# A change to a kernel

A Trainium2 kernel in raw Bass. Each change is traced through the code before it is run; then its result is given, and at the end why.

## The inputs

From the reference program:

~~~python
D_MODEL = 2048
BATCH = 1
SEQ = 256
DEPTH = 1
MIX_WIDTH = D_MODEL
DIFF_WIDTH = MIX_WIDTH // 2
MLA_WIDTH = MIX_WIDTH - DIFF_WIDTH
DH_DIFF = 64
DV_DIFF = 2 * DH_DIFF
H_DIFF = DIFF_WIDTH // DV_DIFF
QK_NOPE = 128
QK_ROPE = 64
QK_HEAD = QK_NOPE + QK_ROPE
V_MLA = 128
H_MLA = MLA_WIDTH // V_MLA
Q_LORA = 512
KV_LORA = 256
ROPE_THETA = 10000.0
D_FF = ((8 * D_MODEL + 3 * 256 - 1) // (3 * 256)) * 256
REL_BUCKETS = 32
REL_MAX_DIST = 128
Q_BLOCK = 128
EPS = 1e-6
Q_DIFF_COLS = H_DIFF * 2 * DH_DIFF
K_DIFF_COLS = H_DIFF * 2 * DH_DIFF
V_DIFF_COLS = H_DIFF * DV_DIFF
IN_COLS = Q_DIFF_COLS + K_DIFF_COLS + V_DIFF_COLS + Q_LORA + KV_LORA + QK_ROPE
MIX_WIDTH_2 = D_MODEL
GROUP_WIDTH = MIX_WIDTH_2 // 4
HEAD_DIM = 128
N_HEADS_PER_MIXER = GROUP_WIDTH // HEAD_DIM
CHUNK = 128
SHORT_CONV = 3
CONFORMER_CONV = 31
POOL_WINDOWS = (2, 4, 8, 16)
POOL_GROUP = GROUP_WIDTH // len(POOL_WINDOWS)
D_FF_2 = ((8 * D_MODEL // 3 + 255) // 256) * 256
PLE_DIM = 256
def setup_inputs(seed=0):
    out = dict(first_inputs(seed))
    for name, value in second_inputs(seed + 1).items():
        if name != "x":
            out[name + "_2"] = value
    return out
def setup_inputs(seed=0):
    import zlib
    import numpy as np
    out = dict(_drawn_inputs(seed))
    spreads = {}
    factors = {'g_norm1': 8.0,
     'g_q_diff': 8.0,
     'g_k_diff': 8.0,
     'lambda_vecs': 8.0,
     'g_subln': 24.021,
     'g_q_a': 8.0,
     'g_kv_a': 8.0,
     'g_q_mla': 8.0,
     'g_k_mla': 8.0,
     'g_norm2': 7.48,
     'sgu_ln_g_2': 49.6,
     'sgu_ln_b_2': 200.0,
     'sgu_b_2': 37.192,
     'cf_conv_b_2': 86.373,
     'cf_ln_g_2': 200.0,
     'cf_ln_b_2': 200.0,
     'norm_ple_g_2': 200.0,
     'norm_mix_g_2': 5.242,
     'pool_w_2': 3.689,
     'pool_scale_2': 8.0,
     'norm_ffn_g_2': 8.0,
     'p_2': 8.0,
     'w_ple_gate_2': 8.0,
     'w_ple_proj_2': 8.0}
    for name, (base, spread) in spreads.items():
        noise = np.random.default_rng([zlib.crc32(name.encode()), seed]).standard_normal(out[name].shape)
        drawn = base * np.exp(spread * noise) if base else spread * noise
        out[name] = __import__('jax').numpy.asarray(drawn.astype(out[name].dtype))
    for name, factor in factors.items():
        out[name] = (out[name] * factor).astype(out[name].dtype)
    return out
~~~

## The kernel

This version passes the check below. Parts that the changes do not touch are left out, as marked.

~~~python
import math
from contextlib import ExitStack
import concourse.bass as bass
import numpy as np
from concourse import mybir
F32 = mybir.dt.float32
F32R = mybir.dt.float32r
I32 = mybir.dt.int32
ALU = mybir.AluOpType
ACT = mybir.ActivationFunctionType
AX = mybir.AxisListType
P = 128
S = 256
TT = S // P
D = 2048
KT = D // P
NW = 512
PK = 2
UP = KT // PK
DFF = 5632
FFN_STEPS = DFF // NW
RAW, SPLIT = 6, 3
HEADS = 8
# ... lines 24 to 30 left out
EIGHTHS = 8
# ... lines 32 to 43 left out
AHEAD = SPLIT
GELU_C = math.sqrt(2.0 / math.pi)
CONF_TAPS, SHORT_TAPS = 31, 3
# ... lines 47 to 61 left out
def pool_matrices():
    s, t = np.arange(S)[:, None], np.arange(S)[None, :]
    out = []
    for w in POOL_WINDOWS:
        inside = ((s <= t) & (s > t - w)).astype(np.float64)
# ... lines 67 to 75 stand in the diff
        n += size
# ... lines 77 to 93 stand in the diff
LAT_TAIL = 832 - NW
def in1_piece(p):
    if p < UP * IN1_WOVEN:
        return p % IN1_WOVEN, p // IN1_WOVEN
    return p // UP, p % UP
def in1_end(r):
    return 1 + max(p for p in range(8 * UP) if in1_piece(p)[0] == r)
def in1_width(p):
# ... lines 102 to 108 stand in the diff
OUT2_PIECES = [(u, j) for first, end in ((0, 4), (4, 6), (6, 8)) for u in (0, 1) for j in range(first, end)] + \
# ... lines 110 to 117 stand in the diff
    return 4 + b % (3 if b < AUX["mix1"] else 4)
def aux_before(b):
    return next((k for k in range(b - 1, -1, -1) if aux_bank(k) == aux_bank(b)), None)
def build(nc, io):
    with ExitStack() as ctx:
        def sem(name):
            return ctx.enter_context(nc.semaphore(name))
        base = 16512
        def at(name, kb, shape, dt=F32):
            return nc.alloc_sbuf_tensor_at(name, shape, dt, offset=base + int(kb * 1024))
# ... lines 128 to 132 left out
        fm_hi = at("fm_hi", 68, [P, KT, S], F32R)
        fm_lo = at("fm_lo", 84, [P, KT, S], F32R)
        fm_t = at("fm_t", 84, [P, KT, S])
        gate = at("gate", 100, [P, D])
# ... lines 137 to 142 left out
        col_a, col_b, col_c = columns[:, 0:P], columns[:, P:P + 75], columns[:, 2 * P:2 * P + 4 * CONF_TAPS]
# ... lines 144 to 149 left out
        gain2 = at("gain2", 110.8125, [P, KT])
        shift2 = at("shift2", 110.875, [P, KT])
        unit_gain = at("unit_gain", 110.9375, [P, KT])
# ... lines 153 to 167 left out
        gate2 = at("gate2", 114, [P, D])
# ... lines 169 to 191 left out
        gate2_bias = at("gate2_bias", 122, [P, D])
# ... lines 193 to 199 left out
        mix_hi = at("mix_hi", 114, [P, KT, S], F32R)
        mix_lo = at("mix_lo", 162, [P, KT, S], F32R)
        z = at("z", 130, [P, TT, 4096])
        part = at("part", 16, [P, 2, 4, S])
# ... lines 204 to 212 left out
        bn = at("bn", 106, [P, 8, 6])
        mean_var = at("mean_var", 106.25, [P, 8, 2])
# ... lines 215 to 224 stand in the diff
        ps = ctx.enter_context(nc.psum_tensor("ps", [P, 8, NW], F32))
        raw_landed = [sem(f"raw_landed{i}") for i in range(RAW)]
        hi_ready, lo_ready, pieces_used = sem("hi_ready"), sem("lo_ready"), sem("pieces_used")
        ada_landed = [sem(f"ada_landed{i}") for i in range(ADA)]
        ada_used, rows_ready, c_ready, ada_folded = sem("ada_used"), sem("rows_ready"), sem("c_ready"), sem("ada_folded")
        gated, h1_ready, lo_dve = sem("gated"), sem("h1_ready"), sem("lo_dve")
        unit_read, down_read = sem("unit_read"), sem("down_read")
        aux_filled, aux_drained = sem("aux_filled"), sem("aux_drained")
        stage_hi, stage_lo = sem("stage_hi"), sem("stage_lo")
        small_landed, x_landed, consts_ready = sem("small_landed"), sem("x_landed"), sem("consts_ready")
        gate_landed, bias_row_landed = [sem(f"gate_landed{i}") for i in range(ADA)], sem("bias_row_landed")
# ... lines 236 to 248 left out
        bias_used = sem("bias_used")
        tanh_done, hidden_ready, hidden_turned = sem("tanh_done"), sem("hidden_ready"), sem("hidden_turned")
        hid_hi_ready, hid_lo_ready = sem("hid_hi_ready"), sem("hid_lo_ready")
        out_landed = sem("out_landed")
        y_ready, sub_ready, sub_squared = sem("y_ready"), sem("sub_ready"), sem("sub_squared")
        pool_step, silu_step = sem("pool_step"), sem("silu_step")
        x_ready, x_cols, x_squared = sem("x_ready"), sem("x_cols"), sem("x_squared")
        block2_landed, sgu_masked, p_landed, final_landed = sem("block2_landed"), sem("sgu_masked"), sem("p_landed"), sem("final_landed")
        conf_ready, conf_padded, conf_centred = sem("conf_ready"), sem("conf_padded"), sem("conf_centred")
        sq_ready, conf_y, conf_silu = sem("sq_ready"), sem("conf_y"), sem("conf_silu")
        gelu_in, gelu_tanh, v_ready, su_ready = sem("gelu_in"), sem("gelu_tanh"), sem("v_ready"), sem("su_ready")
        short_ready, pooled_ready = sem("short_ready"), sem("pooled_ready")
# ... lines 261 to 266 stand in the diff
                for n, u in enumerate(order):
                    for j in range(UP):
                        p = FIRST[name] + n * UP + j
                        if name == "in2" and (n, j) == (0, RAW):
                            sp.wait_ge(x_cols, 4)
                            for dst, key in ((sgu_g, "sgu_ln_g_2"), (sgu_b, "sgu_ln_b_2")):
                                sp.dma_start(dst[:, :], bass.AP(io[key].tensor, 0, [[0, P], [1, NW]])).then_inc(block2_landed, 16)
                            sp.dma_start(sgu_rows[:, :, :], io["sgu_w_2"].rearrange("h t s -> t h s")).then_inc(block2_landed, 16)
                            sp.dma_start(pool_w[:, :, :], io["pool_w_2"].rearrange("g c d -> c g d")).then_inc(block2_landed, 16)
                            sp.dma_start(pool_m[:, :, :, :], io["pool_m"].rearrange("(t p) w s -> p t w s", p=P)).then_inc(block2_landed, 16)
                        piece(p, p % RAW, view, j, u)
            units("in2", io["w_in_2"], IN2_ORDER)
            for n, (u, j) in enumerate(OUT2_PIECES):
                p = FIRST["out2"] + n
# ... lines 281 to 293 stand in the diff
                sp.wait_ge(ready, n)
                sp.dma_start(out[:, t, h * 1024:(h + 1) * 1024], result[:, t, h * 1024:(h + 1) * 1024]).then_inc(out_landed, 16)
            sp.wait_ge(out_landed, 2 * TT * 16)
        def sp_ffn(sp, piece, name, g_view, u_view, d_view, between=None):
            f = FIRST[name]
            for m in range(2 * UP):
                if m == RAW and between:
                    between()
                piece(f + m, (f + m) % RAW, (g_view, u_view)[m // UP], m % UP, 0)
            with sp.Fori(0, FFN_STEPS - 1) as i:
                for m in range(24):
                    p = i * 24 + f + 16 + m
                    slot = (f + 16 + m) % RAW
                    if m < 16:
                        piece(p, slot, (g_view, u_view)[m // UP], m % UP, i + 1)
                    else:
                        d = m - 16
                        piece(p, slot, d_view, i * 2 + d % 2, d // 2)
            for d in range(8):
                p = f + 16 + 24 * (FFN_STEPS - 1) + d
                piece(p, p % RAW, d_view, (FFN_STEPS - 1) * 2 + d % 2, d // 2)
# ... lines 315 to 321 left out
        def _(sp):
            def piece(p, slot, view, j, u, width=NW):
                if not isinstance(p, int) or p >= RAW:
                    sp.wait_ge(pieces_used, p - RAW + 1)
                sp.dma_start(raw[:, slot, :, 0:width], weight_tile(view, u, j, width)).then_inc(raw_landed[slot], 16)
# ... lines 327 to 363 left out
            for h in range(HEADS):
                ada(ADA_FIRST[G_GATE] + 2 * h)
                ada(ADA_FIRST[G_GATE] + 2 * h + 1)
                if h + 2 < HEADS:
                    sp.wait_ge(bias_used, h + 1)
                    bias_load(h + 2)
            for k in range(HEADS + GATE2_RING):
                gate2_load(k)
# ... lines 372 to 384 stand in the diff
            f, o = FIRST["in2"], FIRST["out2"]
            following = [f + AHEAD + LATE]
            def his(end):
                splits(following[0], end)
                following[0] = end
            def squares_last(u):
                cols = slice(u * NW, (u + 1) * NW)
# ... lines 392 to 437 left out
            for k in range(2):
                act.wait_ge(aux_filled, AUX["pool_w"] + k + 1)
                for e in range(2):
                    g = 2 * k + e
                    last = act.activation(mix_part(3)[:, g, :], ps[:, aux_bank(AUX["pool_w"] + k), e * S:(e + 1) * S], ACT.Copy,
                                          scale=col_b[:, 48 + g:49 + g])
# ... lines 444 to 455 left out
            for k in range(2):
                act.wait_ge(aux_filled, AUX["su"] + k + 1)
                act.activation(mix_part(0)[:, 2 * k:2 * k + 2, :].rearrange("p k t -> p (k t)"), ps[:, aux_bank(AUX["su"] + k), :], ACT.Copy,
                               scale=0.5).then_inc(part_hi, 1)
# ... lines 460 to 466 left out
            act.activation(mix_part(1), part[:, 0, :, :], ACT.Copy).then_inc(part_hi, 1)
            his(o + 11)
            act.wait_ge(conf_y, 1)
            for b in range(4):
                last = act.activation(part[:, 1, b, :], conv[:, b, :], ACT.Tanh, scale=col_half[:, b:b + 1], bias=col_half[:, 4 + b:5 + b])
            last.then_inc(conf_silu, 1)
            his(o + 13)
            act.wait_ge(part_ready, 2)
# ... lines 475 to 486 stand in the diff
                    act.wait_ge(rstd_ready, 5)
                if u >= 2:
# ... lines 489 to 491 left out
                for t in range(TT):
                    if u == 3 and t == 0:
                        act.wait_ge(first_tile, 2)
                    elif u == 3:
                        act.wait_ge(pieces_used, PIECES)
# ... lines 497 to 503 left out
        def act_ffn(env, name, done, operand_while):
            act, split, splits, split_body = env
# ... lines 506 to 523 left out
            first = f + 2 * UP + AHEAD
# ... lines 525 to 531 left out
            hidden_hi(i + done + 1)
            gate_tanh(i, i * 24 + f + 24)
            split_body(i, first, 24, range(8, 20))
            hidden_hi(i + done + 2, last_hi, 0)
# ... lines 536 to 542 stand in the diff
        def _(act):
            def split(p, slot, hi_slot, rounds, width=NW):
                act.wait_ge(raw_landed[slot], rounds)
                if not isinstance(p, int) or p >= SPLIT:
                    act.wait_ge(pieces_used, p - SPLIT + 1)
                act.activation(w_hi[:, hi_slot, :, 0:width], raw[:, slot, :, 0:width], ACT.Copy).then_inc(hi_ready, 1)
            def splits(a, b, width=NW):
                for p in range(a, min(b, PIECES)):
                    split(p, p % RAW, p % SPLIT, 16 * (p // RAW + 1), width)
            def split_body(i, a, body, which):
                for m in which:
                    p = a + m
# ... lines 555 to 562 stand in the diff
                            last = act.activation(dst[:, kt, :], src, ACT.Copy, scale=scale)
                        else:
                            last = act.activation(dst[:, kt, :], src, ACT.Identity, scale=scale, bias=shift[:, kt:kt + 1])
                    last.then_inc(stage_hi, 1)
            def squares_x(before, u):
                act.wait_ge(x_cols, before + u + 1)
                cols = slice(u * NW, (u + 1) * NW)
# ... lines 570 to 572 left out
            def operand_while(p, unit_pieces, before, bank, gain, late=True, ahead=0):
                if not ahead:
                    splits(p + AHEAD, p + 2 * unit_pieces + AHEAD)
                for u in range(4):
                    squares_x(before, u)
                    following = p + (2 + u) * unit_pieces + AHEAD
                    if ahead and u == 0:
                        splits(following, following + 1)
                    if ahead and u == 3:
                        splits(p + 4 * unit_pieces + AHEAD + LATE, p + 4 * unit_pieces + AHEAD + LATE + ahead)
                    operand_hi(fm_hi, gain, 2 * u + 2, bank, 2 * u)
                    if u < 2:
                        splits(following + (ahead if u == 0 else 0), following + unit_pieces)
                    if u == 2 and late:
                        splits(p + 4 * unit_pieces + AHEAD, p + 4 * unit_pieces + AHEAD + LATE)
            def scale_second(q):
                act.activation(y[:, 0, q * NW:(q + 1) * NW], x[:, 0, q * NW:(q + 1) * NW], ACT.Copy,
                               scale=rstd[:, 0:1]).then_inc(y_scaled, 1)
# ... lines 591 to 719 left out
            for u in range(4):
                if u < 3:
                    splits(82 + 8 * u + AHEAD, 90 + 8 * u + AHEAD)
                cols = slice(u * NW, (u + 1) * NW)
                for t in range(TT):
# ... lines 725 to 738 stand in the diff
            rests(FIRST["in2"] + AHEAD, LO_MIX)
            pool.wait_ge(block2_landed, 5 * 16)
            pool.affine_select(out=sgu_rows[:, :, :], in_=sgu_rows[:, :, :], compare_op=ALU.is_ge, fill=0.0, base=0,
                               pattern=[[0, 4], [-1, P]], channel_multiplier=1).then_inc(sgu_masked, 1)
            pool.wait_ge(part_hi, 5)
# ... lines 744 to 755 stand in the diff
                half, steps = ROPE // 2, [0]
                def stepped(ins):
# ... lines 758 to 791 left out
            def rest(p, slot, hi_slot, width=NW):
                pool.wait_ge(hi_ready, p + 1)
                pool.tensor_tensor(w_lo[:, slot, :, 0:width], raw[:, slot, :, 0:width], w_hi[:, hi_slot, :, 0:width],
                                   ALU.subtract).then_inc(lo_ready, 1)
            def rests(a, b, width=NW):
                for p in range(a, min(b, PIECES)):
                    rest(p, p % RAW, p % SPLIT, width)
# ... lines 799 to 803 left out
            def ada(n):
# ... lines 805 to 808 left out
                pool.dma_start(ada_raw[:, n % ADA, :], io["w_ada"][n]).then_inc(ada_landed[n % ADA], 16)
# ... lines 810 to 813 left out
            pool.memset(unit_gain[:, :], 1.0).then_inc(consts_ready, 1)
            pool.wait_ge(pool_step, 1)
            pool.affine_select(out=ident[:, :], in_=ident[:, :], compare_op=ALU.not_equal, fill=1.0, base=0,
                               pattern=[[-1, P]], channel_multiplier=1).then_inc(consts_ready, 1)
# ... lines 818 to 823 stand in the diff
            dve, link, aux, rsqrt = env["dve"], env["link"], env["aux"], env["rsqrt"]
            mean_to_rstd, x_norm, operand_lo, copy_unit = env["mean_to_rstd"], env["x_norm"], env["operand_lo"], env["copy_unit"]
            f, o, lows = FIRST["in2"], FIRST["out2"], env["lows"]
# ... lines 827 to 971 left out
            conf = part[:, 1, :, :].rearrange("p k t -> p (k t)")
# ... lines 973 to 977 left out
            dve.scalar_tensor_tensor(mix_lo[:, 8:12, :].rearrange("p k t -> p (k t)"), conf, 0.5,
                                     mix_hi[:, 8:12, :].rearrange("p k t -> p (k t)"), ALU.mult, ALU.subtract).then_inc(part_lo, 1)
            for u in range(4):
# ... lines 981 to 990 stand in the diff
                if u:
# ... lines 992 to 1011 stand in the diff
                for t in range(TT):
                    e = emb_t[:, u % 2, t, :]
                    dve.wait_ge(emb_tanh, TT * u + t + 1)
                    link(dve.scalar_tensor_tensor(e, e, 1.0, emb[:, t, cols], ALU.add, ALU.mult))
                    if t == TT - 1:
                        dve.sem_inc(unit_read, 1)
                    dve.tensor_tensor(x[:, t, cols], x[:, t, cols], e, ALU.add).then_inc(x_cols, 1)
# ... lines 1019 to 1036 left out
        def dve_ffn(env, name, done, next_gain):
# ... lines 1038 to 1056 left out
            def add_down(m, d, end, pair=lambda d: 4 + 2 * (d % 2)):
                dve.wait_ge(pieces_used, end)
                cols = slice(d * NW, (d + 1) * NW)
                if not done:
                    for t in range(TT):
                        product = ps[:, pair(d) + t, :]
# ... lines 1063 to 1078 left out
            for d in range(4):
                add_down(i * 4 + 4 * done + d, d, i * 24 + f + 34 + 2 * d)
                if d == 1:
                    hidden_lo(i + done + 2, last_hi, last_lo, 0)
            f += 16 + 24 * (FFN_STEPS - 1)
            for d in range(4):
                m = 4 * (done + FFN_STEPS - 1) + d
# ... lines 1086 to 1093 stand in the diff
        @block.vector
        def _(dve):
            counts = {"step": 0, "aux": 0, "stage": OPERANDS["cq"], "low": LO_MIX}
            def link(ins):
                counts["step"] += 1
                ins.then_inc(step, 1)
                dve.wait_ge(step, counts["step"])
# ... lines 1101 to 1117 left out
            def norm_x():
                dve.wait_ge(sumsq_act, 5)
                link(dve.tensor_reduce(ssq[:, 0:2], x_sq.rearrange("p (t u) -> p t u", t=TT), AX.X, ALU.add))
                mean_to_rstd(2, D)
                dve.sem_inc(rstd_ready, 1)
                for q in range(4):
                    dve.tensor_scalar(y[:, 1, q * NW:(q + 1) * NW], x[:, 1, q * NW:(q + 1) * NW], rstd[:, 1:2], None,
                                      ALU.mult).then_inc(y_ready, 1)
# ... lines 1126 to 1133 left out
            def operand_lo(hi, lo, gain, banks, start=0):
                for k in range(start, banks):
                    bank = aux()
                    counts["stage"] += 1
                    dve.wait_ge(stage_hi, counts["stage"])
                    for kt in (2 * k, 2 * k + 1):
                        last = dve.scalar_tensor_tensor(lo[:, kt, :], bank[:, kt % 2 * S:(kt % 2 + 1) * S], gain[:, kt:kt + 1],
                                                        hi[:, kt, :], ALU.mult, ALU.subtract)
                    last.then_inc(stage_lo, 1)
                    dve.wait_ge(stage_lo, counts["stage"])
                    dve.sem_inc(aux_drained, 1)
            def h2_lo(k):
                bank = aux()
                counts["stage"] += 1
                dve.wait_ge(stage_hi, counts["stage"])
                if k >= 4:
                    dve.wait_ge(stage_lo, counts["stage"] - 4)
                for kt in (2 * k, 2 * k + 1):
                    last = dve.tensor_scalar(stage[:, k % 4, kt % 2 * S:(kt % 2 + 1) * S], bank[:, kt % 2 * S:(kt % 2 + 1) * S],
                                             gain2[:, kt:kt + 1], shift2[:, kt:kt + 1], ALU.mult, ALU.add)
                link(last)
                dve.sem_inc(aux_drained, 1)
                dve.tensor_tensor(fm_lo[:, 2 * k:2 * k + 2, :].rearrange("p k t -> p (k t)"), stage[:, k % 4, :],
                                  fm_hi[:, 2 * k:2 * k + 2, :].rearrange("p k t -> p (k t)"), ALU.subtract).then_inc(stage_lo, 1)
            def rest(p):
                slot, width = p % RAW, in1_width(p) if p < FIRST["q_b"] else NW
                dve.wait_ge(hi_ready, p + 1)
                dve.tensor_tensor(w_lo[:, slot, :, 0:width], raw[:, slot, :, 0:width], w_hi[:, p % SPLIT, :, 0:width],
                                  ALU.subtract).then_inc(lo_dve, 1)
# ... lines 1163 to 1171 left out
            def lows(end):
                for p in range(counts["low"], end):
                    rest(p)
                counts["low"] = max(counts["low"], end)
                if end == LO_POOL:
                    counts["low"] = LO_PLE
# ... lines 1178 to 1389 left out
            for s in range(2 * HEADS + 2):
# ... lines 1391 to 1410 left out
                if s in (13, 14):
                    t = s - 13
                    v = y[:, t, 0:1024].rearrange("p (h d) -> p h d", d=VW)
# ... lines 1414 to 1429 stand in the diff
                        gate2_piece(HEADS + k // 3)
# ... lines 1431 to 1436 stand in the diff
                        if t == 0:
                            dve.wait_ge(first_tile, 1)
                        else:
                            dve.wait_ge(pieces_used, end)
                        dve.tensor_tensor(evac2[:, t, :], ps[:, 2 * ((15 + u) % 2) + t, :], gate[:, cols], ALU.mult).then_inc(last_gated, 1)
                        dve.wait_ge(last_gated, t + 1)
                        dve.tensor_tensor(x[:, t, cols], x[:, t, cols], evac2[:, t, :], ALU.add).then_inc(x_ready, 1)
                    dve.wait_ge(x_ready, 5)
                    dve.sem_inc(unit_read, 1)
                    continue
                dve.wait_ge(pieces_used, end)
                for t in range(TT):
                    last = dve.tensor_tensor(evac2[:, t, :], ps[:, 2 * ((15 + u) % 2) + t, :], gate[:, u * NW:(u + 1) * NW], ALU.mult)
                last.then_inc(unit_read, 1)
                dve.wait_ge(unit_read, 16 + u)
                for t in range(TT):
# ... lines 1453 to 1472 stand in the diff
            pe, fill, turn_tiles, turn_y, product, unit, unit_by_tiles = (env[k] for k in ("pe", "fill", "turn_tiles", "turn_y", "product", "unit", "unit_by_tiles"))
            f = FIRST["in2"]
            def z_unit(n, part=None):
                if n == 0:
# ... lines 1477 to 1485 stand in the diff
                return lambda kt, t: tile[:, t, kt * P:(kt + 1) * P]
            def column_sums(tile):
# ... lines 1488 to 1490 left out
                last.then_inc(aux_filled, 1)
# ... lines 1492 to 1525 left out
            for t in range(TT):
# ... lines 1527 to 1530 left out
                last.then_inc(aux_filled, 1)
# ... lines 1532 to 1534 left out
            turn_tiles(2, token_tiles(work[:, 0, :].rearrange("p (t n) -> p t n", t=TT)))
            pe.wait_ge(su_ready, 1)
            turn_tiles(2, token_tiles(work[:, 1, :].rearrange("p (t n) -> p t n", t=TT)))
# ... lines 1538 to 1544 stand in the diff
            out_part(0, 2, range(4, 8))
            pe.wait_ge(unit_read, N_OUT1 + 8)
            turn_tiles(2, token_tiles(z[:, :, 1536:2048]))
# ... lines 1548 to 1556 left out
            env["turn_x"](4, 0)
            out_part(2, 18, range(4, 16))
# ... lines 1559 to 1591 stand in the diff
                pe.wait_ge(hidden_ready, n)
                for k in range(4):
# ... lines 1594 to 1597 left out
            def down(m, p, like, ds=range(4)):
                for d in ds:
                    pe.wait_ge(down_read, LEAD + m + d - 1)
# ... lines 1601 to 1622 left out
            pe.wait_ge(hid_lo_ready, done + FFN_STEPS)
            for d in range(4):
                if d >= 2:
                    pe.wait_ge(down_read, LEAD + m + d - 1)
                    env["turn_x"](8 if done else 0, d - 2)
# ... lines 1628 to 1635 stand in the diff
            def fill():
                b = counts["aux"]
                counts["aux"] += 1
# ... lines 1639 to 1642 left out
            def turn_tiles(banks, src, start=0):
                for k in range(start, banks):
                    bank = fill()
                    for e in range(2):
                        for t in range(TT):
                            last = pe.transpose(bank[:, e * S + t * P:e * S + (t + 1) * P], src(2 * k + e, t), ident[:, :])
                    last.then_inc(aux_filled, 1)
            def turn_y(n, start=0, banks=8):
                def src(kt, t):
                    if t == 0 and kt % 4 == 0:
                        pe.wait_ge(y_scaled, 4 * (n - 1) + kt // 4 + 1)
                        pe.wait_ge(y_ready, 4 * (n - 1) + kt // 4 + 1)
                    return y[:, t, kt * P:(kt + 1) * P]
                turn_tiles(banks, src, start)
            def product(hi, lo, kts, p, banks, width=NW, like=None, operand_after=None, mixers=False, part=None, tiles=range(TT)):
                like = p if like is None else like
                for kt in part or range(kts):
                    piece = like + kt // PK
# ... lines 1661 to 1663 left out
                    if kt % PK == 0:
                        if operand_after is not None:
                            pe.wait_ge(stage_lo, operand_after + kt // 2 + 1)
                        by_dve, count = low_count(piece)
# ... lines 1668 to 1676 left out
            def unit(r, hi, lo, kts, p, width=NW, operand_after=None, mixers=False, part=None):
                if r >= 2 and (part is None or part.start == 0):
                    pe.wait_ge(unit_read, r - 1)
                product(hi, lo, kts, p, (ps[:, 2 * (r % 2), :], ps[:, 2 * (r % 2) + 1, :]), width, None, operand_after, mixers, part)
            def unit_by_tiles(r, hi, lo, p, late):
                early = KT - PK * late
                unit(r, hi, lo, KT, p, part=range(0, early))
                banks = (ps[:, 2 * (r % 2), :], ps[:, 2 * (r % 2) + 1, :])
                product(hi, lo, KT, p, banks, part=range(early, KT), tiles=(0,)).then_inc(first_tile, 1)
                product(hi, lo, KT, p, banks, part=range(early, KT), tiles=(1,))
            def ada(n):
# ... lines 1688 to 1699 left out
                for q in range(4):
                    kt = 4 * m + q if group < EIGHTHS else m
# ... lines 1702 to 1711 left out
            def turn_columns(group):
                pe.wait_ge(rows_ready, group + 1)
                bank = fill()
                rows = mod_rows[:, group % 4, :] if group < G_SHIFT2 else half_rows[:, group - G_SHIFT2, :]
# ... lines 1716 to 1724 stand in the diff
                for q in range(4):
                    bank = fill()
                    pe.matmul(bank, ones[32 * q:32 * q + 1, :], row[32 * q:32 * q + 1, :], start=True, stop=True)\
                      .then_inc(aux_filled, 1)
            def turn_x(before, u):
# ... lines 1730 to 1733 left out
            def in1(p):
                r, j = in1_piece(p)
                bank, width = IN1_BANKS[r], in1_width(p)
                product(fm_hi, fm_lo, KT, p - j, (ps[:, bank, :], ps[:, bank + 1, :]), width, operand_after=OPERANDS["h1"],
                        part=range(PK * j, PK * j + PK))
# ... lines 1739 to 1879 left out
            for u in range(4):
                if u == 3:
                    unit_by_tiles(15 + u, fm_hi, fm_lo, FIRST["out1"] + UP * u, SPLIT)
                    continue
# ... lines 1884 to 1890 stand in the diff
WEIGHTS = ("w_in", "w_q_b", "w_kv_b", "w_out", "w_gate", "w_up", "w_down", "w_in_2", "w_out_2", "w_gate_2", "w_up_2", "w_down_2",
           "w_ple_proj_2", "w_ple_gate_2")
# ... lines 1893 to 1899 left out
    for first, end, part in ADA_GROUPS:
# ... lines 1901 to 1940 left out
    arrays, io, given = {}, {}, {}
# ... lines 1942 to 1949 left out
        io[name] = nc.dram_tensor(f"in_{name}", a.shape, F32, kind="ExternalInput").ap()
# ... lines 1951 to 1954 left out
~~~

## The check

Each version is built for the chip and then run in the instruction-level simulator with its race detector on. The run must end, and the outputs must be finite and agree with the reference within bounds. A version can fail by a data race, a semaphore race, a deadlock, NaN or inf, wrong values, a read of memory that it has not written, or a refusal by the build. The simulator fills memory that was never written with NaN and refuses most reads of bytes that still belong to an earlier tile.

## Change 1, to the kernel above

~~~diff
--- before.py
+++ after.py
@@ -67,9 +67,9 @@
         out.append(inside / np.minimum(t + 1, w) - (s == t))
     return np.stack(out, axis=1).astype(np.float32)
 def stages():
-    sizes = (("in1", 8 * UP), ("q_b", 3 * 2), ("kv_b", 4), ("out1", 4 * UP),
+    sizes = (("in1", 8 * UP), ("q_b", 3 * 2), ("kv_b", 4), ("out1", 4 * UP), ("ple_p", 4),
              ("ffn1", FFN_STEPS * (2 * UP + 4 * 2)), ("in2", 8 * UP), ("out2", 4 * UP),
-             ("ffn2", FFN_STEPS * (2 * UP + 4 * 2)), ("ple_p", 4), ("ple_g", 4 * UP))
+             ("ffn2", FFN_STEPS * (2 * UP + 4 * 2)), ("ple_g", 4 * UP))
     first, n = {}, 0
     for name, size in sizes:
         first[name] = n
@@ -77,17 +77,16 @@
     return first, n
 FIRST, PIECES = stages()
 LO_DVE = FIRST["ffn1"] + UP
-LO_MIX, LO_POOL, LO_PLE = FIRST["in2"] + 6, FIRST["ffn2"] + UP, FIRST["ple_p"]
+LO_MIX, LO_POOL, LO_PLE = FIRST["in2"] + 6, FIRST["ffn2"] + UP, FIRST["ple_g"] + 6
+LOW_RANGES = ((FIRST["ple_p"], True), (FIRST["ffn1"], False), (LO_DVE, True), (LO_MIX, False), (LO_POOL, True), (LO_PLE, False),
+              (PIECES, True))
 def low_count(p):
-    if p < LO_DVE:
-        return True, p + 1
-    if p < LO_MIX:
-        return False, p + 1 - LO_DVE
-    if p < LO_POOL:
-        return True, LO_DVE + p + 1 - LO_MIX
-    if p < LO_PLE:
-        return False, LO_MIX - LO_DVE + p + 1 - LO_POOL
-    return True, LO_DVE + LO_POOL - LO_MIX + p + 1 - LO_PLE
+    start, counts = 0, {True: 0, False: 0}
+    for end, by_dve in LOW_RANGES:
+        if p < end:
+            return by_dve, counts[by_dve] + p + 1 - start
+        counts[by_dve] += end - start
+        start = end
 IN1_ORDER = (6, 7, 0, 1, 2, 3, 4, 5)
 IN1_WOVEN = 3
 IN1_BANKS = (0, 2, 4, 2, 0, 2, 0, 2)
@@ -102,7 +101,8 @@
     return LAT_TAIL if in1_piece(p)[0] == 1 else NW
 IN2_ORDER = (5, 6, 7, 0, 1, 2, 4, 3)
 N_SMALL = 3
-N_OUT1, N_OUT2 = 19, 31
+N_OUT1, N_OUT2 = 23, 35
+N_PLE = 19
 MIX_ORDER = (3, 0, 1, 2)
 LATE, LATE_TILES = 1, 4
 MIX_TILES = [4 * g + k for g in MIX_ORDER for k in range(4)]
@@ -110,8 +110,8 @@
     [(u, j) for u in (2, 3) for j in range(UP)]
 OUT2_ENDS = (14, 16, 24, 32)
 LEAD = 4
-AUX = {"cols": (2, 9, 10, 11, 12, 13, 14, 15, 19, 20), "cq": 16, "ckv": 18, "mix1": 21, "gate": 29, "h2": 33, "gate2": 41, "in2": 45, "conf": 53, "pool": 56, "pool_w": 58, "su": 64, "ffn2": 70, "p": 78, "ple": 79}
-OPERANDS = {"h1": 0, "cq": 8, "ckv": 10, "mix1": 11, "h2": 19}
+AUX = {"cols": (2, 9, 10, 11, 12, 13, 14, 15, 19, 20), "cq": 16, "ckv": 18, "mix1": 21, "gate": 29, "p": 33, "gate2": (34, 35, 40, 41), "h2": (36, 37, 38, 39, 42, 43, 44, 45), "in2": 46, "conf": 54, "pool": 57, "pool_w": 59, "su": 65, "ffn2": 71, "ple": 79}
+OPERANDS = {"h1": 0, "cq": 8, "ckv": 10, "mix1": 11, "p": 19, "h2": 20, "in2": 28, "ffn2": 36, "ple": 44}
 def aux_bank(b):
     if b in AUX["cols"][:EIGHTHS]:
         return 6
@@ -215,10 +215,12 @@
         pool_m = at("pool_m", 197, [P, TT, 4, S])
         sgu_wt = at("sgu_wt", 186.75, [P, 4, P])
         pool_w = at("pool_w", 205, [P, 4, P])
-        p_rows = at("p_rows", 198, [P, TT, S])
-        p_hi = at("p_hi", 200, [P, 2, S], F32R)
-        p_lo = at("p_lo", 202, [P, 2, S], F32R)
-        emb = at("emb", 130, [P, TT, D])
+        p_rows = at("p_rows", 201, [P, TT, S])
+        p_hi = at("p_hi", 203, [P, 2, S], F32R)
+        p_lo = at("p_lo", 205, [P, 2, S], F32R)
+        emb_first = at("emb_first", 162, [P, TT, D])
+        emb = at("emb", 178, [P, TT, D])
+        emb_kept = nc.dram_tensor("emb_kept", (P, TT, D), F32, kind="Internal").ap()
         emb_t = at("emb_t", 146, [P, 2, TT, NW])
         final_g = at("final_g", 100, [P, D])
         result = at("result", 154, [P, TT, D])
@@ -261,6 +263,7 @@
         part_ready, part_hi, part_lo = sem("part_ready"), sem("part_hi"), sem("part_lo")
         tap_done, emb_tanh = sem("tap_done"), sem("emb_tanh")
         last_act, last_dve, first_tile, last_gated = sem("last_act"), sem("last_dve"), sem("first_tile"), sem("last_gated")
+        emb_spilled, emb_landed = sem("emb_spilled"), sem("emb_landed")
         block = ctx.enter_context(nc.Block())
         def sp_block2(sp, piece):
             def units(name, view, order):
@@ -281,13 +284,10 @@
                 piece(p, p % RAW, io["w_out_2"], MIX_TILES[j * PK] // PK, u)
             def before_ffn2():
                 sp.wait_ge(x_cols, 8)
-                sp.dma_start(p_rows[:, :, :], io["p_2"].rearrange("b (t p) c -> p (b t) c", p=P)
-                             if len(io["p_2"].shape) == 3 else io["p_2"].rearrange("(t p) c -> p t c", p=P)).then_inc(p_landed, 16)
+                sp.wait_ge(emb_spilled, 16)
+                sp.dma_start(emb[:, :, :], emb_kept).then_inc(emb_landed, 16)
                 sp.dma_start(final_g[:, :], bass.AP(io["final_norm_g_2"].tensor, 0, [[0, P], [1, D]])).then_inc(final_landed, 16)
             sp_ffn(sp, piece, "ffn2", io["w_gate_2"], io["w_up_2"], io["w_down_2"], before_ffn2)
-            for u in range(4):
-                p = FIRST["ple_p"] + u
-                piece(p, p % RAW, io["w_ple_proj_2"], 0, u)
             units("ple_g", io["w_ple_gate_2"], range(4))
             out = io["out"].rearrange("b (t p) d -> p (b t) d", p=P)
             for t, h, ready, n in ((1, 0, last_dve, 1), (0, 0, last_act, 1), (1, 1, last_dve, 2), (0, 1, last_dve, 3)):
@@ -372,13 +372,22 @@
                 if k == GATE2_RING:
                     sp.wait_ge(ada_used, ada_steps(ADA_PIECES))
                     sp.dma_start(gate[:, :], bass.AP(io["b_ada"].tensor, 2 * D, [[0, P], [1, D]])).then_inc(bias_row_landed, 16)
+            sp.wait_ge(bias_used, HEADS)
+            sp.dma_start(p_rows[:, :, :], io["p_2"].rearrange("b (t p) c -> p (b t) c", p=P)
+                         if len(io["p_2"].shape) == 3 else io["p_2"].rearrange("(t p) c -> p t c", p=P)).then_inc(p_landed, 16)
             for m in range(RAW, 4 * UP):
                 weights(FIRST["out1"] + m)
                 if m % 3 == 0 and 9 <= m <= 21:
                     gate2_load(HEADS + m // 3)
             sp.wait_ge(gate2_used, KT)
             sp.dma_start(gate2_bias[:, :], bass.AP(io["b_ada"].tensor, 5 * D, [[0, P], [1, D]])).then_inc(bias_row_landed, 16)
-            sp_ffn(sp, piece, "ffn1", io["w_gate"], io["w_up"], io["w_down"])
+            for u in range(4):
+                p = FIRST["ple_p"] + u
+                piece(p, p % RAW, io["w_ple_proj_2"], 0, u)
+            def keep_embedding():
+                sp.wait_ge(unit_read, N_PLE + 4)
+                sp.dma_start(emb_kept, emb_first[:, :, :]).then_inc(emb_spilled, 16)
+            sp_ffn(sp, piece, "ffn1", io["w_gate"], io["w_up"], io["w_down"], keep_embedding)
             sp_block2(sp, piece)
         def act_block2(env, operand_hi, squares_x, operand_while):
             act, split, splits, split_body = env
@@ -475,12 +484,10 @@
             act.activation(mix_part(2), part[:, 1, :, :], ACT.Copy, scale=0.5).then_inc(part_hi, 1)
             his(o + 2 * UP + AHEAD)
             operand_while(FIRST["out2"], UP, 4, AUX["ffn2"], col_b[:, 0:16], ahead=1)
-            operand_hi(p_hi, unit_gain, 1, AUX["p"])
             act_ffn(env, "ffn2", FFN_STEPS, operand_while)
-            splits(FIRST["ple_p"] + AHEAD, FIRST["ple_g"] + AHEAD)
             g = FIRST["ple_g"]
             for u in range(4):
-                splits(g + UP * u + AHEAD, g + UP * (u + 1) + AHEAD)
+                splits(g + UP * u + AHEAD + (LATE if u == 0 else 0), g + UP * (u + 1) + AHEAD)
                 if u < 3:
                     act.wait_ge(pieces_used, g + UP * (u + 1))
                 if u == 0:
@@ -536,7 +543,7 @@
             split_body(i, first, 24, range(20, 24))
             p = f + 16 + 24 * (FFN_STEPS - 1)
             if done:
-                operand_while(p, 2, 8, AUX["ple"], col_b[:, 16:32], False)
+                operand_while(p, 2, 8, AUX["ple"], col_b[:, 16:32])
             else:
                 operand_while(p, 2, 0, AUX["in2"], col_a[:, 112:128])
         @block.scalar
@@ -555,8 +562,9 @@
                     split(i * body + p, p % RAW, p % SPLIT, i * (16 * (body // RAW)) + 16 * (p // RAW + 1))
             def operand_hi(dst, gain, banks, first_bank, start=0, shift=None):
                 for k in range(start, banks):
-                    act.wait_ge(aux_filled, first_bank + k + 1)
-                    bank = ps[:, aux_bank(first_bank + k), :]
+                    b = first_bank + k if isinstance(first_bank, int) else first_bank[k]
+                    act.wait_ge(aux_filled, b + 1)
+                    bank = ps[:, aux_bank(b), :]
                     for kt in (2 * k, 2 * k + 1):
                         src, scale = bank[:, kt % 2 * S:(kt % 2 + 1) * S], gain[:, kt:kt + 1]
                         if shift is None:
@@ -725,14 +733,36 @@
                     act.wait_ge(x_ready, u + 1 + (t if u == 3 else 0))
                     last = act.activation(y[:, t, cols], x[:, t, cols], ACT.Square, accum_out=x_sq[:, 4 * t + u:4 * t + u + 1])
                 last.then_inc(sumsq_act, 1)
+                if u == 1:
+                    operand_hi(p_hi, unit_gain, 1, AUX["p"])
+            def embedding_unit(u):
+                act.wait_ge(pieces_used, FIRST["ple_p"] + u + 1)
+                act.wait_ge(unit_read, N_PLE + u)
+                for t in range(TT):
+                    last = act.activation(emb_first[:, t, u * NW:(u + 1) * NW], ps[:, 2 * ((N_PLE + u) % 2) + t, :], ACT.Copy, scale=0.5)
+                last.then_inc(unit_read, 1)
+            f = FIRST["ffn1"]
+            embedding_unit(0)
+            splits(FIRST["ple_p"] + AHEAD, f)
+            splits(f, f + 1)
             act.wait_ge(rstd_ready, 2)
             scale_second(0)
             scale_second(1)
-            operand_hi(fm_hi, gain2, 4, AUX["h2"], shift=shift2)
+            embedding_unit(1)
+            operand_hi(fm_hi, gain2, 2, AUX["h2"], shift=shift2)
+            splits(f + 1, f + 2)
+            embedding_unit(2)
             scale_second(2)
+            operand_hi(fm_hi, gain2, 3, AUX["h2"], 2, shift2)
+            embedding_unit(3)
+            splits(f + 2, f + 3)
+            operand_hi(fm_hi, gain2, 4, AUX["h2"], 3, shift2)
             scale_second(3)
-            splits(FIRST["ffn1"] + AHEAD, FIRST["ffn1"] + 2 * AHEAD)
-            operand_hi(fm_hi, gain2, 8, AUX["h2"], 4, shift2)
+            splits(f + AHEAD, f + AHEAD + 1)
+            operand_hi(fm_hi, gain2, 6, AUX["h2"], 4, shift2)
+            splits(f + AHEAD + 1, f + AHEAD + 2)
+            operand_hi(fm_hi, gain2, 8, AUX["h2"], 6, shift2)
+            splits(f + AHEAD + 2, f + 2 * AHEAD)
             act_ffn(act_ffn_env, "ffn1", 0, operand_while)
             act_block2(act_ffn_env, operand_hi, squares_x, operand_while)
         def pool_block2(pool, rests, rest_loop):
@@ -744,12 +774,13 @@
             pool.wait_ge(part_lo, 2)
             pool.tensor_tensor(mix_lo[:, 4:8, :], part[:, 0, :, :], mix_hi[:, 4:8, :], ALU.subtract).then_inc(part_lo, 1)
             pool_ffn(rests, rest_loop, "ffn2", LO_POOL - FIRST["ffn2"])
+            rests(FIRST["ple_g"] + AHEAD, LO_PLE)
         def pool_ffn(rests, rest_loop, name, first):
             f = FIRST[name]
             rests(f + first, f + 16 + AHEAD)
             rest_loop(f + 16 + AHEAD, FFN_STEPS - 1, 24)
             p = f + 16 + 24 * (FFN_STEPS - 1)
-            rests(p + AHEAD, min(p + UP + AHEAD, LO_PLE) if name == "ffn2" else p + UP + AHEAD)
+            rests(p + AHEAD, p + UP + AHEAD)
         @block.gpsimd
         def _(pool):
             def mla_operands():
@@ -818,6 +849,7 @@
             for n in range(ADA, ADA_FIRST[G_GATE]):
                 ada(n)
             mla_operands()
+            rests(FIRST["ple_p"], FIRST["ffn1"])
             pool_ffn(rests, rest_loop, "ffn1", LO_DVE - FIRST["ffn1"])
             pool_block2(pool, rests, rest_loop)
         def dve_block2(env):
@@ -981,10 +1013,10 @@
                 lows(o + OUT2_ENDS[u] + 2)
                 dve.wait_ge(pieces_used, o + OUT2_ENDS[u])
                 for t in range(TT):
-                    last = dve.tensor_tensor(x[:, t, u * NW:(u + 1) * NW], ps[:, 2 * ((27 + u) % 2) + t, :],
+                    last = dve.tensor_tensor(x[:, t, u * NW:(u + 1) * NW], ps[:, 2 * ((N_OUT2 - 4 + u) % 2) + t, :],
                                              x[:, t, u * NW:(u + 1) * NW], ALU.add)
                 last.then_inc(unit_read, 1)
-                dve.wait_ge(unit_read, 28 + u)
+                dve.wait_ge(unit_read, N_OUT2 - 3 + u)
                 dve.sem_inc(x_cols, 1)
                 if u == 1:
                     lows(o + OUT2_ENDS[1] + AHEAD + 1)
@@ -992,20 +1024,13 @@
                     operand_lo(fm_hi, fm_lo, col_b[:, 0:16], 2 * u, 2 * u - 2)
             lows(FIRST["ffn2"] + AHEAD + 2)
             operand_lo(fm_hi, fm_lo, col_b[:, 0:16], 8, 6)
-            operand_lo(p_hi, p_lo, unit_gain, 1)
             lows(FIRST["ffn2"] + 6)
             x_norm(2)
             lows(LO_POOL)
             dve_ffn(env, "ffn2", FFN_STEPS, col_b[:, 16:32])
-            for u in range(4):
-                lows(LO_PLE + u + AHEAD)
-                dve.wait_ge(pieces_used, FIRST["ple_p"] + u + 1)
-                for t in range(TT):
-                    last = dve.tensor_scalar(emb[:, t, u * NW:(u + 1) * NW], ps[:, 2 * ((N_OUT2 + u) % 2) + t, :], 0.5, None, ALU.mult)
-                last.then_inc(unit_read, 1)
-            lows(FIRST["ple_g"] + AHEAD)
             x_norm(3)
             dve.wait_ge(final_landed, 16)
+            dve.wait_ge(emb_landed, 16)
             for u in range(4):
                 cols = slice(u * NW, (u + 1) * NW)
                 lows(min(FIRST["ple_g"] + UP * (u + 1) + AHEAD, PIECES))
@@ -1086,8 +1111,6 @@
                 add_down(m, d, f + 2 * d + 2, lambda d: 2 * ((d + 1) % 2))
                 dve.wait_ge(down_read, LEAD + m + 1)
                 dve.sem_inc(x_cols, 1)
-                if done and d >= 2:
-                    env["lows"](LO_PLE + 2 * d - 3)
                 if d:
                     env["operand_lo"](fm_hi, fm_lo, next_gain, 2 * d, 2 * d - 2)
             env["operand_lo"](fm_hi, fm_lo, next_gain, 8, 6)
@@ -1414,16 +1437,16 @@
                     dve.tensor_tensor(v, v, spread(8 * t, VW), ALU.mult).then_inc(sub_ready, 1)
             operand_lo(fm_hi, fm_lo, gsub, 8)
             following = FIRST["out1"] + AHEAD
-            def add_gate(row, bias_row, landed):
+            def add_gate(row, bias_row, landed, parts=range(4)):
                 dve.wait_ge(bias_row_landed, landed)
-                for q in range(4):
+                for q in parts:
                     bank = aux()
                     dve.tensor_tensor(row[:, q * NW:(q + 1) * NW], bank, bias_row[:, q * NW:(q + 1) * NW], ALU.add)\
                        .then_inc(aux_drained, 1)
                 dve.wait_ge(aux_drained, counts["aux"])
             for u in range(4):
                 end = FIRST["out1"] + UP * (u + 1)
-                for p in range(following, min(end + AHEAD, FIRST["ffn1"])):
+                for p in range(following, min(end + AHEAD, FIRST["ple_p"])):
                     rest(p)
                     k = p - FIRST["out1"] - AHEAD
                     if k % 3 == 2 and HEADS + k // 3 < KT:
@@ -1431,6 +1454,8 @@
                 following = end + AHEAD
                 if u == 0:
                     add_gate(gate, gate, 16)
+                if u == 2:
+                    operand_lo(p_hi, p_lo, unit_gain, 1)
                 if u == 3:
                     cols = slice(u * NW, (u + 1) * NW)
                     for t in range(TT):
@@ -1453,20 +1478,22 @@
                     last = dve.tensor_tensor(x[:, t, u * NW:(u + 1) * NW], x[:, t, u * NW:(u + 1) * NW], evac2[:, t, :], ALU.add)
                 last.then_inc(x_ready, 1)
                 dve.wait_ge(x_ready, u + 1)
+            norm_x()
+            add_gate(gate2, gate2_bias, 32, range(0, 2))
+            h2_lo(0)
             rest(FIRST["ffn1"])
-            norm_x()
-            h2_lo(0)
-            for k in range(1, AHEAD):
+            h2_lo(1)
+            rest(FIRST["ffn1"] + 1)
+            h2_lo(2)
+            h2_lo(3)
+            rest(FIRST["ffn1"] + 2)
+            add_gate(gate2, gate2_bias, 32, range(2, 4))
+            for k in range(4, UP):
+                if k % 2 == 0:
+                    rest(FIRST["ffn1"] + AHEAD + k // 2 - 2)
+                h2_lo(k)
+            for k in range(AHEAD + 2, UP):
                 rest(FIRST["ffn1"] + k)
-                h2_lo(k)
-            h2_lo(AHEAD)
-            for k in range(AHEAD, 2 * AHEAD):
-                rest(FIRST["ffn1"] + k)
-            for k in range(AHEAD + 1, UP):
-                h2_lo(k)
-                if k >= UP - 2:
-                    rest(FIRST["ffn1"] + k)
-            add_gate(gate2, gate2_bias, 32)
             dve_ffn(env, "ffn1", 0, col_a[:, 112:128])
             dve_block2(env)
         def pe_block2(env, counts):
@@ -1477,9 +1504,9 @@
                     pe.wait_ge(down_read, LEAD + 4 * FFN_STEPS - 1)
                     b = 2 * (N_OUT1 % 2)
                     banks = (ps[:, b, :], ps[:, b + 1, :])
-                    product(fm_hi, fm_lo, KT, f, banks, operand_after=27, part=range(LATE_TILES))
+                    product(fm_hi, fm_lo, KT, f, banks, operand_after=OPERANDS["in2"], part=range(LATE_TILES))
                     env["turn_x"](0, 3)
-                    product(fm_hi, fm_lo, KT, f, banks, operand_after=27, part=range(LATE_TILES, KT))
+                    product(fm_hi, fm_lo, KT, f, banks, operand_after=OPERANDS["in2"], part=range(LATE_TILES, KT))
                     return
                 unit(N_OUT1 + n, fm_hi, fm_lo, KT, f + UP * n, part=part)
             def token_tiles(tile):
@@ -1538,7 +1565,7 @@
             z_unit(7, range(8, KT))
             o = FIRST["out2"]
             def out_part(u, first, part):
-                unit(27 + u, mix_hi, mix_lo, KT, o + first - part.start // PK, mixers=True, part=part)
+                unit(N_OUT2 - 4 + u, mix_hi, mix_lo, KT, o + first - part.start // PK, mixers=True, part=part)
             out_part(0, 0, range(0, 4))
             pe.wait_ge(tap_done, 4 * CONF_TAPS)
             column_sums(conv)
@@ -1559,33 +1586,27 @@
             env["turn_x"](4, 1)
             out_part(3, 24, range(0, 16))
             env["turn_x"](4, 2)
-            pe_ffn(env, "ffn2", FFN_STEPS, N_OUT2, AUX["ple"], 35)
-            for u in range(4):
-                unit(N_OUT2 + u, p_hi, p_lo, 2, FIRST["ple_p"] + u, operand_after=43 if u == 0 else None)
-            for u in range(4):
-                if u == 3:
-                    unit_by_tiles(N_OUT2 + 4 + u, fm_hi, fm_lo, FIRST["ple_g"] + UP * u, SPLIT)
-                    continue
-                unit(N_OUT2 + 4 + u, fm_hi, fm_lo, KT, FIRST["ple_g"] + UP * u, operand_after=44 if u == 0 else None)
+            pe_ffn(env, "ffn2", FFN_STEPS, N_OUT2, AUX["ple"], OPERANDS["ffn2"])
+            g, after = FIRST["ple_g"], OPERANDS["ple"]
+            pe.wait_ge(down_read, LEAD + 2 * 4 * FFN_STEPS - 1)
+            unit(N_OUT2, fm_hi, fm_lo, KT, g, operand_after=after, part=range(LATE_TILES))
+            env["turn_x"](8, 3)
+            unit(N_OUT2, fm_hi, fm_lo, KT, g + LATE_TILES // PK, operand_after=after + LATE_TILES // PK, part=range(LATE_TILES, KT))
+            for u in range(1, 3):
+                unit(N_OUT2 + u, fm_hi, fm_lo, KT, g + UP * u)
+            unit_by_tiles(N_OUT2 + 3, fm_hi, fm_lo, g + UP * 3, SPLIT)
         def pe_ffn(env, name, done, units, aux_before, operand_after):
             pe, product = env["pe"], env["product"]
             f = FIRST[name]
             def gate_first():
-                banks, early = (ps[:, 0, :], ps[:, 1, :]), range(LATE_TILES if done else 6)
+                banks, early = (ps[:, 0, :], ps[:, 1, :]), range(LATE_TILES)
                 pe.wait_ge(unit_read, units)
-                if not done:
-                    product(fm_hi, fm_lo, KT, f, banks, NW, f, operand_after, part=range(0, 2))
-                    env["turn_y"](2, 2, 4)
-                product(fm_hi, fm_lo, KT, f, banks, NW, f, operand_after, part=early if done else range(2, 6))
+                product(fm_hi, fm_lo, KT, f, banks, NW, f, operand_after, part=early)
                 if done:
                     env["turn_x"](4, 3)
-                    pe.wait_ge(p_landed, 16)
-                    env["turn_tiles"](1, lambda kt, t: p_rows[:, t, kt * P:(kt + 1) * P])
                 else:
                     env["turn_y"](2, 4, 8)
                 product(fm_hi, fm_lo, KT, f, banks, NW, f, operand_after, part=range(early.stop, KT))
-                if not done:
-                    env["sum_gate2"]()
             def up(p, like):
                 product(fm_hi, fm_lo, KT, p, (ps[:, 2, :], ps[:, 3, :]), NW, like)
             def turn_hidden(n, bank=4):
@@ -1628,8 +1649,6 @@
                 b = 2 * ((d + 1) % 2)
                 product(last_hi, last_lo, 4, p + 2 * d, (ps[:, b, :], ps[:, b + 1, :]), NW, p + 2 * d)
             env["turn_x"](8 if done else 0, 2)
-            if done:
-                env["turn_x"](8, 3)
         @block.tensor
         def _(pe):
             counts = {"aux": 0}
@@ -1716,9 +1735,9 @@
                 for b in range(4):
                     last = pe.transpose(bank[:, b * P:(b + 1) * P], rows[:, b * P:(b + 1) * P], ident[:, :])
                 last.then_inc(aux_filled, 1)
-            def sum_gate2():
+            def sum_gate2(parts):
                 pe.wait_ge(gate2_used, KT)
-                for q in range(4):
+                for q in parts:
                     bank = fill()
                     pe.matmul(bank, ones[:, :], gate2[:, q * NW:(q + 1) * NW], start=True, stop=True).then_inc(aux_filled, 1)
             def spread_gate(row):
@@ -1884,7 +1903,19 @@
                 unit(15 + u, fm_hi, fm_lo, KT, FIRST["out1"] + UP * u, operand_after=OPERANDS["mix1"] if u == 0 else None)
                 if u == 0:
                     spread_gate(gate_rows)
+                if u == 1:
+                    pe.wait_ge(p_landed, 16)
+                    turn_tiles(1, lambda kt, t: p_rows[:, t, kt * P:(kt + 1) * P])
+            def embedding_unit(u):
+                unit(N_PLE + u, p_hi, p_lo, 2, FIRST["ple_p"] + u, operand_after=OPERANDS["p"] if u == 0 else None)
+            embedding_unit(0)
+            embedding_unit(1)
+            sum_gate2(range(0, 2))
             turn_y(2, 0, 2)
+            embedding_unit(2)
+            embedding_unit(3)
+            turn_y(2, 2, 4)
+            sum_gate2(range(2, 4))
             pe_ffn(pe_env, "ffn1", 0, N_OUT1, AUX["in2"], OPERANDS["h2"])
             pe_block2(pe_env, counts)
 CONSTANTS = {"pool_m": pool_matrices}
~~~

### Trace

1. Hunks in diff order.
   - `stages`, `LOW_RANGES`, `low_count`: `ple_p` moves ahead of `ffn1`, and the split of low parts between DVE and Pool is redrawn.
   - `N_OUT1`, `N_OUT2`, `N_PLE`, `AUX`, `OPERANDS`: unit, aux-bank and operand numbers are shifted.
   - Buffers: `p_rows`, `p_hi`, `p_lo`, `emb` move. `emb_first` (162 KB), the DRAM tensor `emb_kept`, and the semaphores `emb_spilled`, `emb_landed` are new.
   - SP: p load, `ple_p` pieces, spill in ffn1, reload before ffn2.
   - ACT: `embedding_unit`, new split order, `operand_hi` taking a tuple.
   - Pool: rests for `ple_p` and the first `ple_g` pieces.
   - DVE: `add_gate` in parts, new h2 order, embedding evacuation removed.
   - PE: embedding units after out1, `sum_gate2(parts)`, and a `ple_g` unit 0 cut around `turn_x(8, 3)`.

2. Piece numbers. With UP = 8: in1 0, q_b 64, kv_b 70, out1 74, ple_p 106, ffn1 110, in2 374, out2 438, ffn2 470, ple_g 734, PIECES 766. `LO_DVE` = 118, `LO_MIX` = 380, `LO_POOL` = 478, `LO_PLE` = 740. Pool owns 106..109, 118..379 and 478..739.
   - Pool's calls: `rests(106,110)`; 118..128; the loop 129..368; 369..376; 377..379; then 478..488; loop 489..728; 729..736; `rests(737, 740)`. No gap.
   - DVE: out1 up to 105, then 110, 111, 112, 113, 114, 115..117, later 380..477, then `counts["low"] = LO_PLE`. It agrees with `low_count`.

3. ACT split order. The out1 loop ends at 101..108, then 109, 110, 111, 112, 113, 114, 115. Consecutive, and the end matches `f + 2 * AHEAD` as before.

4. Does the h2 interleave hang? PE fills 34, 35 (gate2), 36, 37, then 38, 39, then 40, 41, then 42..45. DVE takes them in that order. Fill 38 (bank 6) needs 34 drained by `add_gate(..., range(0, 2))`. Fill 40 (bank 4) needs 36 drained by `h2_lo(0)`. `split(110)` needs pieces_used 108, which embedding unit 1 gives. `split(113)` needs 111, which the early tiles of ffn1 give. Those tiles need stage_lo 21 and 22 and lo_dve 107, 108, all earlier on DVE. It runs.

5. Unit counts. `N_PLE` = 19: ACT waits `unit_read` 19..22 before each of its increments, giving 23. In2 then runs 23..30 and out2 31..34, and `N_OUT2` = 35. Parity of the banks is unchanged. Increments by ACT follow DVE's nineteenth through the wait, so no mixed count.

6. p operand. `operand_hi(p_hi, ...)` at ACT u = 1 follows the PE turn into aux 33. DVE's `operand_lo` at u = 2 makes stage_lo 20, and the PE wait is 19 + 0 + 1 = 20. Bank 5's previous user, aux 29, is drained by the first `add_gate`. Closed.

7. Spill of `emb_first` and its neighbour. `keep_embedding` waits `unit_read` 23, then reads 162..178 KB. `mix_lo` is at 162 as well, and Pool writes `mix_lo[:, 4:8, :]` in block 2. The only wait on `emb_spilled` is in `before_ffn2`, after out2. Is the DMA's read ordered before those writes? There is no direct wait. Later weight DMAs go on the same SP queue with 128 partitions, and their `raw_landed` counts are waited. The Trainium skill's DMA page says that a semaphore increment lands only after every earlier write of that SDMA engine, so an order exists through the same sixteen engines. Whether the race detector credits it is not shown. A possible fault, not a certain one. The read back is ordered by `sp.wait_ge(emb_spilled, 16)` and DVE's `emb_landed` wait.

8. `ple_g` unit 0, first part. `unit(N_OUT2, ..., g, operand_after=after, part=range(LATE_TILES))` has r = 35, banks 2 and 3. `down_read` is awaited to 4 + 88 - 1 = 91, which covers d = 2, the last user of banks 2 and 3. kt 0..3 consume pieces 734 and 735, waiting stage_lo 45 and 46. pieces_used reaches 736.

9. `ple_g` unit 0, second part: `unit(N_OUT2, fm_hi, fm_lo, KT, g + LATE_TILES // PK, operand_after=after + LATE_TILES // PK, part=range(LATE_TILES, KT))`. Does `product` count kt from the part's start or from 0? Its lines are `for kt in part or range(kts)`, `piece = like + kt // PK`, and `pe.wait_ge(stage_lo, operand_after + kt // 2 + 1)`. kt is absolute. `out_part` confirms it with `o + first - part.start // PK`, and `z_unit` passes the same `f` and the same `operand_after` for both of its parts. So the offset of 2 is added twice.

10. Running it with like = 736 and operand_after = 46.
   - kt 4: piece 738, stage_lo 46 + 2 + 1 = 49. `split(738)` needs pieces_used 736, which is met.
   - kt 6: piece 739, stage_lo 50.
   - kt 8: piece 740, stage_lo 51.
   - kt 10: piece 741, stage_lo 52.
   - kt 12: piece 742, stage_lo 46 + 6 + 1 = 53.

   Pieces 736 and 737 are never multiplied.

11. How high does stage_lo go? `OPERANDS["ple"]` = 44, with eight operands of the last normalisation, so 52 in all. On DVE, `operand_lo(fm_hi, fm_lo, next_gain, 8, 6)` at the end of ffn2 is the last producer; after it come `x_norm(3)`, the embedding reads and the tail, with no further operand printed. 53 cannot arrive. PE stops at kt 12. pieces_used stays at 740 and DVE's wait for the end of unit 0 (742) is never met, so ACT, DVE and SP stop too.

12. Could an error be met earlier in step 10? PE waits for the low part of each shifted piece, so its reads follow the writes. The low count for 738 also implies that Pool has finished 736 before SP reloads that slot. No race is added there.

13. Weighing. The wait for stage_lo 53 against a total of 52 is certain on every schedule. The unguarded reuse of 162..178 KB comes earlier but depends on how DMA order is credited. The forecast is a hang of PE in the first unit of `ple_g`, with a reported race as the lesser possibility.

Verdict before the run: it deadlocks (chance of passing: 3 in 100).

### Result

The version deadlocked.

~~~text
DeadlockException: Deadlock detected!
simulate(): machine quiescent with 11 timeline(s) still parked — deadlock:
  The program has branches, so an instruction said to be still to come may never run.
  Core 0: PE is stuck at I-12221 (EventSemaphore, just before kernel.py:1692): stage_lo (Sem125) is 52 and must be >= 53. Everything found on this core that adds to it has run; DVE I-5854 (TensorScalarPtr, kernel.py:1163) is the last in program order.
  Core 0: ACT is stuck at I-2997 (Activation, kernel.py:555): pieces_used (Sem108) is 740 and must be >= 741. PE I-12233 (Matmult, kernel.py:1692) would add 1, but comes 12 instructions after I-12221, where PE is stuck; 25 more instructions would add to it.
  Core 0: SP is stuck at I-1128 (DMACopy, kernel.py:326): pieces_used (Sem108) is 740 and must be >= 741. PE I-12233 (Matmult, kernel.py:1692) would add 1, but comes 12 instructions after I-12221, where PE is stuck; 25 more instructions would add to it.
  Core 0: DVE is stuck at I-5897 (TensorT
~~~

## Trying a fix

Steps 9 to 11 found this: PE's stage_lo 52 against 53 is kt 12 with operand_after 46, and ACT's and SP's pieces_used 740 against 741 follow. `kt` is absolute, so the second part needs `g` and `after` unchanged. Other printed split units already do this.

~~~diff
--- before.py
+++ after.py
@@ -1592,5 +1592,5 @@
             unit(N_OUT2, fm_hi, fm_lo, KT, g, operand_after=after, part=range(LATE_TILES))
             env["turn_x"](8, 3)
-            unit(N_OUT2, fm_hi, fm_lo, KT, g + LATE_TILES // PK, operand_after=after + LATE_TILES // PK, part=range(LATE_TILES, KT))
+            unit(N_OUT2, fm_hi, fm_lo, KT, g, operand_after=after, part=range(LATE_TILES, KT))
             for u in range(1, 3):
                 unit(N_OUT2 + u, fm_hi, fm_lo, KT, g + UP * u)
~~~

With 734 and 44 as bases, kt 4 to 15 take pieces 736 to 741 and wait for stage_lo 47 to 52, so pieces_used reaches 742 and DVE, ACT and SP go on. Nothing is added to memory or counts. What remains is the tail never yet run: the later ple_g units and the embedding reads at 178 KB. A late report on the spill of `emb_first` is possible, but the failed run had already passed the writes of `mix_lo` in block 2. Chance of passing: 88 in 100.

The patched version passed the check.

The pass confirms the absolute bases: the first `ple_g` unit ends, and the later ones and the embedding reads run through (the patched version was not run on a chip). The patch cures the fault and gives up nothing, since the split around `env["turn_x"](8, 3)` stays. No second fault showed. The spill of `emb_first` and the new buffer places were tested only together with the rest.

## Why change 1 failed

The deciding rule comes from the code: `product` walks the positions of `part` in the whole unit, so the base piece and the base operand of a part are those that position 0 would have. Where the pieces of a unit follow one another, as in `ple_g`, every part takes the same two bases. Before the change `ple_g` unit 0 was one call, which had no second base to offset. A chip would hang too: the Trainium skill's page on debugging hangs names unsatisfiable semaphore waits as a cause.

The trace in hindsight. The forecast of a hang was right, and steps 9 to 11 decided it.

Step 11 misplaces one stop: "DVE's wait for the end of unit 0 (742) is never met, so ACT, DVE and SP stop too". DVE first runs `lows(min(FIRST["ple_g"] + UP * (u + 1) + AHEAD, PIECES))`, whose end is 745, and `rest(743)` needs hi_ready 744 from the parked `split(743)`. The printed wait for 742 is ACT's, `act.wait_ge(pieces_used, g + UP * (u + 1))`; DVE's next printed wait after that `lows` call is for `emb_tanh`.

The doubt of step 7 about `emb_first` and `mix_lo` is settled for the simulator only. The patched version keeps those lines and no race was reported.

To carry over. When a unit is cut into two parts around other work, check whether the loop index inside the shared routine is absolute before offsetting the base arguments, and compare the last wait of the second part with the total that its semaphore can reach.
